# A change to a kernel

A Trainium2 kernel in Tile. Each change is traced through the code before it is run; then its result is given, and at the end why.

## The inputs

From the reference program:

~~~python
D_MODEL = 1024
BATCH = 1
SEQ = 256
DEPTH = 2
PLE_DIM = 256
EPS = 1e-6
ROPE_THETA = 10000.0
CONV_WIDTH = D_MODEL // 2
CONV_K = 3
ATT_HEADS = 8
ATT_HEAD_DIM = 64
ATT_WIDTH = ATT_HEADS * ATT_HEAD_DIM
IDX_HEADS = 8
IDX_DIM = 64
IDX_ROPE_DIM = 32
TOPK_MAX = 256
Q_BLOCK = 128
DN_HEADS = 8
DN_DK = 128
DN_DV = 128
DN_CONV_K = 4
DN_CHUNK = 64
D_FF = -(-8 * D_MODEL // (3 * 256)) * 256
EVEN_SPLITS = (CONV_WIDTH, CONV_WIDTH, CONV_WIDTH, ATT_WIDTH, ATT_WIDTH, ATT_WIDTH, IDX_HEADS * IDX_DIM, IDX_DIM, IDX_HEADS)
EVEN_IN = sum(EVEN_SPLITS)
EVEN_MIX = CONV_WIDTH + ATT_WIDTH
DN_QKV = 2 * DN_HEADS * DN_DK + DN_HEADS * DN_DV
ODD_SPLITS = (DN_QKV, DN_HEADS * DN_DV, DN_HEADS, DN_HEADS)
ODD_IN = sum(ODD_SPLITS)
ODD_MIX = DN_HEADS * DN_DV
N_EVEN = (DEPTH + 1) // 2
N_ODD = DEPTH // 2
GRID_W = 64
CTX_LEN = 256
MIX_WIDTH = D_MODEL
FOURIER_WIDTH = MIX_WIDTH // 4
N_FOURIER_HEADS = 4
FOURIER_HEAD_DIM = FOURIER_WIDTH // N_FOURIER_HEADS
HEAD_DIM = 128
def setup_inputs(seed=0):
    out = dict(first_inputs(seed))
    for name, value in second_inputs(seed + 1).items():
        if name != "x":
            out[name + "_2"] = value
    return out
def setup_inputs(seed=0):
    import zlib
    import numpy as np
    out = dict(_drawn_inputs(seed))
    spreads = {}
    factors = {'norm_mix_g': 3.418,
     'norm_ffn_g': 5.142,
     'ev_q_norm_g': 8.0,
     'ev_k_norm_g': 8.0,
     'ev_ik_ln_g': 7.858,
     'ev_ik_ln_b': 8.0,
     'od_a_log': 2.848,
     'od_o_norm_g': 8.0,
     'ple_post_norm_g': 4.436,
     'ple_norm_g': 8.0,
     'ctx_2': 4.733,
     'ada_b_2': 3.318,
     'norm1_g_2': 8.0,
     'norm2_g_2': 8.0,
     'pool_scale_2': 3.663,
     'q_norm_g_2': 8.0,
     'k_norm_g_2': 8.0}
    for name, (base, spread) in spreads.items():
        noise = np.random.default_rng([zlib.crc32(name.encode()), seed]).standard_normal(out[name].shape)
        drawn = base * np.exp(spread * noise) if base else spread * noise
        out[name] = __import__('jax').numpy.asarray(drawn.astype(out[name].dtype))
    for name, factor in factors.items():
        out[name] = (out[name] * factor).astype(out[name].dtype)
    return out
~~~

## The kernel

This version passes the check below. Parts that the changes do not touch are left out, as marked.

~~~python
import numpy as np
from contextlib import ExitStack
import concourse.bass as bass
import concourse.tile as tile
from concourse import mybir
F32 = mybir.dt.float32
F32R = mybir.dt.float32r
I32 = mybir.dt.int32
U32 = mybir.dt.uint32
AF = mybir.ActivationFunctionType
ALU = mybir.AluOpType
AX = mybir.AxisListType
PSUM = bass.MemoryType.PSUM
T = 256
D = 1024
KB = D // 128
# ... lines 17 to 21 left out
def const_arrays():
# ... lines 23 to 26 left out
    def pack(which, items):
        cols = [np.asarray(a, f).reshape(128, -1) for _, a in items]
        o = 0
        for (name, _), c in zip(items, cols):
            lay[name] = (which, o, c.shape[1])
            o += c.shape[1]
        out[which] = np.concatenate(cols, 1)
    pack("const_i", [("ident", np.eye(128))])
# ... lines 35 to 78 left out
    for name, m in (("cn", blk(cn)), ("sn", blk(sn)), ("csd", np.concatenate([cd, sd], 1)),
                    ("pool", np.concatenate([blk(pool[g]) for g in range(4)], 1)),
                    ("c2", blk(c2)), ("s2", blk(s2))):
        lay2[name] = (sum(c.shape[1] for c in cols), m.shape[1])
        cols.append(m)
# ... lines 84 to 89 stand in the diff
        self.nc = tc.nc
        self.I = I
        self.out = out
        self.dbg = dbg or {}
        self.stop = stop
# ... lines 95 to 97 left out
    def pool(self, name, bufs=1, space=None):
# ... lines 99 to 101 left out
    def ca(self, name):
        which, o, n = LAY_A[name]
        return self.ct[which][:, o:o + n]
    def const(self, which, pool, eng):
        self.ct[which] = t = pool.tile([128, CONSTS[which].shape[1]], F32, name=which)
        eng.dma_start(t, self.I[which])
    def bc(self, ap, n, off=0):
        return bass.AP(tensor=ap.tensor, offset=ap.offset + off, ap=[[0, 128], [1, n]])
    def ps(self, tag="x"):
        return self.psp.tile([128, 512], F32, tag=tag, name="ps_" + tag, bufs=self.psb[tag])
# ... lines 112 to 127 left out
    def wpieces(self, W, c0, n, k0=0, nk=KB):
        per = max(1, min(nk, 2048 // n))
        w = min(n, 512)
        for a in range(0, nk, per):
# ... lines 132 to 135 left out
            self.nc.sync.dma_start(v, W[r0:r0 + m * 128, c0:c0 + n].rearrange("(k p) n -> p k n", p=128))
# ... lines 137 to 149 left out
        mm = self.nc.tensor.matmul
        mm(out, ah, bh, start=start, stop=False)
        mm(out, ah, bl, start=False, stop=False)
        mm(out, al, bh, start=False, stop=stop)
    def gemm_tok(self, xT, W, c0, n, tag="a", k0=0, nk=KB, head=0, tail=0, ntb=2, first=0):
        acc = [self.ps(tag) for _ in range(ntb)]
        held = []
        def flush():
            for j in range(ntb):
                tb = (first + j) % ntb
                s = slice(tb * 128, tb * 128 + 128)
# ... lines 161 to 163 left out
        for k, _, h, l in self.wpieces(W, c0, n, k0, nk):
# ... lines 165 to 168 left out
    def gemm_feat(self, xT, W, c0, n, tag="a", nk=KB):
        mm = self.nc.tensor.matmul
        acc = [self.ps(tag) for _ in range((n + 255) // 256)]
        for k, _, h, l in self.wpieces(W, c0, n, 0, nk):
            for b in range(n // 128):
                s = slice(b * 128, b * 128 + 128)
# ... lines 175 to 179 left out
    def gemm_narrow(self, xT, W, c0, pool, name, tag=None):
        nc = self.nc
        p = self.ps("b")
        for k, _, h, l in self.wpieces(W, c0, 128):
# ... lines 184 to 186 left out
            nc.tensor.matmul(o, l, xT[0][:, k], start=False, stop=(k == KB - 1))
# ... lines 188 to 190 left out
        for tb in range(2):
            nc.tensor.transpose(p[:, tb * 128:(tb + 1) * 128], f[:, tb * 128:(tb + 1) * 128], self.ident)
# ... lines 193 to 198 left out
    def xt_tiles(self, nk=KB, tag="xT", pool=None, bufs=1):
# ... lines 200 to 225 left out
        for tb in range(2):
# ... lines 227 to 232 left out
    def norm_T(self, h, gsrc, fill=1, g=None):
        nc = self.nc
        g = g or self.gain_row(gsrc)
        xh, xl = self.xt_tiles(KB)
        for tb in range(2):
            r = self.tok_rstd(h, tb)
            s = slice(tb * 128, tb * 128 + 128)
            for kk in range(0, KB, 4):
                c = slice(kk * 128, kk * 128 + 512)
                x = self.wk.tile([128, 512], F32, tag="xn", name="xn", bufs=3)
                nc.vector.scalar_tensor_tensor(x, h[:, tb, c], r, g[:, c], op0=ALU.mult, op1=ALU.mult)
                p = self.ps("b")
                for j in range(4):
                    nc.tensor.transpose(p[:, j * 128:(j + 1) * 128], x[:, j * 128:(j + 1) * 128], self.ident)
# ... lines 247 to 254 left out
    def setup(self):
        nc = self.nc
        I = self.I
# ... lines 258 to 265 left out
        self.ident = self.ca("ident")
# ... lines 267 to 269 left out
    def setup_vec(self):
# ... lines 271 to 295 left out
        nc.tensor.transpose(p[:, 0:48], rows[:48], self.ident[:48, :48])
        nc.tensor.transpose(p[:, 96:192], rows2[:96], self.ident[:96, :96])
        nc.tensor.transpose(p[:, 192:208], rows3[:16], self.ident[:16, :16])
# ... lines 299 to 304 left out
    def rope_tables(self):
# ... lines 306 to 321 left out
        for tb in range(2):
# ... lines 323 to 329 left out
        for which, off in (("cos", 0.25), ("sin", 0.0)):
            n = c.tile([128, 2, 48], F32, name="n_" + which)
# ... lines 332 to 334 left out
            r = c.tile([128, 2, 48], F32, name="r_" + which)
# ... lines 336 to 338 left out
            if which == "cos":
                nc.vector.tensor_scalar(r, r, float(np.float32(np.pi / 2)), None, op0=ALU.add)
            nc.vector.tensor_scalar(r, r, 3.1415925, -3.1415925, op0=ALU.min, op1=ALU.max)
            t = c.tile([128, 2, 48], F32, name="t_" + which)
# ... lines 343 to 352 left out
        for qk in range(2):
            for tb in range(2):
                for hf in range(2):
                    a = slice(hf * 32, hf * 32 + 32)
                    b = slice((1 - hf) * 32, (1 - hf) * 32 + 32)
# ... lines 358 to 361 left out
        for tb in range(2):
# ... lines 363 to 376 left out
    def even_mixer(self):
        nc, I = self.nc, self.I
        W = I["ev_w_in"][0]
        with ExitStack() as es:
# ... lines 381 to 389 left out
            ident = self.ident
# ... lines 391 to 466 left out
            qT = at.tile([128, 4, 256], F32, name="qT")
# ... lines 468 to 492 left out
            for tb in range(2):
# ... lines 494 to 496 left out
                for hp in range(4):
# ... lines 498 to 501 left out
                    for j in range(2):
# ... lines 503 to 514 left out
                        pt = self.ps("b")
# ... lines 516 to 523 left out
                pv = po.rearrange("p (h q) -> p h q", q=128)
# ... lines 525 to 552 left out
    def odd_mixer(self):
        nc, I = self.nc, self.I
        W = I["od_w_in"][0]
        mm = nc.tensor.matmul
        V = nc.vector
        ident = self.ident
        H = 8
        with ExitStack() as es:
# ... lines 561 to 626 left out
            for c in range(2):
                acc = self.gemm_feat(xT, W, 1024 + c * 512, 512)
                for pr in range(2):
# ... lines 630 to 645 left out
                    pv = p.rearrange("p (b m c) -> p b m c", b=2, c=128)
# ... lines 647 to 673 left out
            U = big("U").rearrange("p (b m c) -> p b m c", b=2, c=128)
            for tb in range(2):
                ts = slice(tb * 128, tb * 128 + 128)
                for hf in range(2):
                    p = self.ps("b")
                    pv = p.rearrange("p (m c) -> p m c", c=128)
# ... lines 680 to 689 left out
            for q in range(4):
                s = slice(32 * q, 32 * q + 32)
# ... lines 692 to 697 left out
            def tiles(out, lh, rh):
                for m in range(16):
                    for q in range(4):
                        s = slice(32 * q, 32 * q + 32)
# ... lines 702 to 721 left out
            for m in range(16):
                for q in (0, 2):
                    s, s2_ = slice(32 * q, 32 * q + 32), slice(32 * q + 32, 32 * q + 64)
                    mm(p[s2_, m * 32:(m + 1) * 32], Um[s, m, s2_], E[s, m], start=True, stop=True)
            for q in (1, 3):
                s = slice(32 * q, 32 * q + 32)
                nc.scalar.copy(Wt[s].rearrange("p m c -> p (m c)"), p[s])
            p = self.ps("b")
            for m in range(16):
                for q in (0, 2):
                    s, s2_ = slice(32 * q, 32 * q + 32), slice(32 * q + 32, 32 * q + 64)
                    mm(p[s, m * 32:(m + 1) * 32], Wt[s2_, m], Dp[s2_, m], start=True, stop=True)
                mm(p[32:64, m * 32:(m + 1) * 32], Dp[32:64, m], Wt[32:64, m], start=True, stop=True)
            pv = p.rearrange("p (m c) -> p m c", c=32)
            for q in range(4):
                s = slice(32 * q, 32 * q + 32)
                V.tensor_copy(Um[s, :, s], Dp[s])
            for q in (0, 2):
                s, s2_ = slice(32 * q, 32 * q + 32), slice(32 * q + 32, 32 * q + 64)
                nc.scalar.mul(Um[s, :, s2_], pv[s], -1.0)
# ... lines 742 to 745 left out
            nc.scalar.mul(EW[32:64, :, 0:32], pv[32:64], -1.0)
            for hf in range(2):
                ms = slice(hf * 8, hf * 8 + 8)
                p = self.ps("b")
                pv = p.rearrange("p (m c) -> p m c", c=64)
                for j in range(8):
                    m = hf * 8 + j
                    mm(pv[64:128, j], Um[0:64, m, 64:128], EW[0:64, m], start=True, stop=True)
                nc.scalar.copy(EW[64:128, ms], pv[64:128])
                p = self.ps("b")
                pv = p.rearrange("p (m c) -> p m c", c=64)
                for j in range(8):
                    m = hf * 8 + j
                    mm(pv[0:64, j], EW[64:128, m], Um[64:128, m, 64:128], start=True, stop=True)
                nc.scalar.mul(Um[0:64, ms, 64:128], pv[0:64], -1.0)
                nc.gpsimd.memset(Um[64:128, ms, 0:64], 0.0)
            v = big("v").rearrange("p (b m c) -> p b m c", b=2, c=128)
            for c in range(2):
                acc = self.gemm_feat(xT, W, 2048 + c * 512, 512)
                for pr in range(2):
# ... lines 766 to 770 left out
                    for tb in range(2):
                        for b in range(2):
                            nc.tensor.transpose(p[:, (tb * 2 + b) * 128:(tb * 2 + b + 1) * 128],
                                                y[:, b, tb * 128:(tb + 1) * 128], ident)
                    nc.scalar.copy(v[:, :, h0:h0 + 2, :], p.rearrange("p (b m c) -> p b m c", b=2, c=128))
            qT = big("qT").rearrange("p (h t) -> p h t", t=256)
            ssq = at.tile([128, 2, 8], F32, name="ssq")
            for c in range(2):
                acc = self.gemm_feat(xT, W, c * 512, 512)
                for pr in range(2):
# ... lines 781 to 783 left out
                    nc.scalar.activation(qT[:, h0:h0 + 2], y, AF.Silu)
                    ssp = self.ps("b")
                    sumsq(qT[:, h0:h0 + 2], ssp, 0)
                    V.tensor_copy(ssq[:, :, h0:h0 + 2], ssp[:, :16].rearrange("p (b h) -> p b h", h=8)[:, :, :2])
                    p = self.ps("b")
                    pv = p.rearrange("p (b m c) -> p b m c", b=2, c=128)
                    for tb in range(2):
                        ts = slice(tb * 128, tb * 128 + 128)
                        for b in range(2):
                            mm(pv[:, tb, b], knT[:, h0 + b, ts], qT[:, h0 + b, ts], start=True, stop=True)
                    V.tensor_tensor(dec[:, :, h0:h0 + 2], pv, dec[:, :, h0:h0 + 2], op=ALU.mult)
# ... lines 795 to 799 left out
            for c in range(2):
                acc = self.gemm_tok(xT, W, 3072 + c * 512, 512)
# ... lines 802 to 805 left out
            yT = self.xt_tiles(KB)
            b4 = lambda a, h0: a[:, h0:h0 + 4, None].to_broadcast([128, 4, 128])
            u0, ud, S, u1 = (v4(t4(n)) for n in ("u0", "ud", "S", "u1"))
            for hf in range(2):
                hs = slice(hf * 4, hf * 4 + 4)
                def heads(lh, rh, tag="a", acc=None, start=True, stop=True):
                    p = acc if acc is not None else self.ps(tag)
                    pv = p.rearrange("p (m c) -> p m c", c=128)
                    for j in range(4):
                        last = mm(pv[:, j], lh(hf * 4 + j), rh(hf * 4 + j), start=start, stop=stop)
                    self.fill(1)
                    return pv
                pv = heads(lambda h: U[:, 0, h], lambda h: v[:, 0, h])
                V.tensor_tensor(u0[:, hs], pv, b4(beta[:, 0], hf * 4), op=ALU.mult)
                V.tensor_tensor(ud[:, hs], u0[:, hs], b4(ed0, hf * 4), op=ALU.mult)
                pv = heads(lambda h: kn[:, h], lambda h: ud[:, h])
                nc.scalar.copy(S[:, hs], pv)
                po = heads(lambda h: dec[:, 0, h], lambda h: u0[:, h])
                nc.scalar.copy(v[:, 0, hs], po)
                pv = heads(lambda h: knT[:, h, 128:256], lambda h: S[:, h])
                t = v4(t4("ud"))
                V.tensor_tensor(t[:, hs], pv, b4(eg1, hf * 4), op=ALU.mult)
                V.tensor_tensor(v[:, 1, hs], v[:, 1, hs], t[:, hs], op=ALU.subtract)
                pq = heads(lambda h: qT[:, h, 128:256], lambda h: S[:, h])
                pv = heads(lambda h: U[:, 1, h], lambda h: v[:, 1, h])
                V.tensor_tensor(u1[:, hs], pv, b4(beta[:, 1], hf * 4), op=ALU.mult)
                V.tensor_tensor(v[:, 1, hs], pq, b4(eg1, hf * 4), op=ALU.mult)
                pv = heads(lambda h: dec[:, 1, h], lambda h: u1[:, h])
                V.tensor_tensor(v[:, 1, hs], v[:, 1, hs], pv, op=ALU.add)
            sso = at.tile([128, 2, 8], F32, name="sso")
            fac = at.tile([128, 2, 8], F32, name="fac")
            for tb in range(2):
# ... lines 838 to 844 left out
                for hf in range(2):
                    hs = slice(hf * 4, hf * 4 + 4)
# ... lines 847 to 849 left out
                    for j in range(4):
                        nc.tensor.transpose(p[:, j * 128:(j + 1) * 128], v[:, tb, hf * 4 + j], ident)
                    ts = slice(tb * 128, tb * 128 + 128)
                    self.split_to(yT[0][:, hs, ts], yT[1][:, hs, ts], p.rearrange("p (m c) -> p m c", c=128))
            self.proj_out(yT, I["od_w_out"][0])
    def ffn(self, i):
# ... lines 856 to 859 left out
        with ExitStack() as es:
            fp = es.enter_context(self.tc.tile_pool(name=f"ffn{i}", bufs=2, side="right", reuse_waits="tile"))
            n = 256
            for c0 in range(0, FF, n):
                last = c0 + n == FF
                hT = self.xt_tiles(2, "hT", fp, 2)
                flat = lambda t: t.rearrange("p b t -> p (b t)")
                sg = fp.tile([128, 512], F32, tag="sg", name="sg", bufs=2)
                g, = self.gemm_feat(xT, wg, c0, n, tag="b")
                nc.scalar.activation(sg, g, AF.Silu)
                u, = self.gemm_feat(xT, wu, c0, n, tag="b")
                nc.vector.tensor_tensor(sg, sg, u, op=ALU.mult)
                self.split_to(flat(hT[0]), flat(hT[1]), sg)
                ps = list(self.wpieces(wd, 0, D, c0 // 128, 2))
# ... lines 874 to 876 left out
                for tb, (k, col, h, l) in order:
                    kk = c0 // 128 + k
                    ts = slice(tb * 128, tb * 128 + 128)
# ... lines 880 to 883 left out
    def ple(self, i):
        nc, I = self.nc, self.I
        with ExitStack() as es:
            pl = es.enter_context(self.tc.tile_pool(name=f"ple{i}", bufs=1, side="right", reuse_waits="tile"))
            xT = self.norm_T(self.h, I["ple_norm_g"][i])
            pt = pl.tile([128, 2, 256], F32, name="ptok")
            nc.scalar.dma_start(pt, I["p"][i, 0].rearrange("(b p) d -> p b d", p=128))
# ... lines 891 to 893 left out
            for k in range(2):
                p = self.ps("b")
                for tb in range(2):
                    nc.tensor.transpose(p[:, tb * 128:(tb + 1) * 128], pt[:, tb, k * 128:(k + 1) * 128], self.ident)
# ... lines 898 to 907 left out
            for c in range(2):
                acc = self.gemm_tok(xT, I["ple_w_gate"][i], c * 512, 512, head=4 - 4 * c, tail=4 * c)
                for tb in range(2):
                    s = slice(c * 512, c * 512 + 512)
                    sg = pl.tile([128, 512], F32, tag="sg", name="sg", bufs=2)
                    nc.scalar.activation(sg, acc[tb], AF.Sigmoid)
                    nc.vector.tensor_tensor(sg, sg, e[:, tb, s], op=ALU.mult)
                    self.resid(self.h, tb, c, sg)
    def ada(self, ap):
        nc, I = self.nc, self.I
        st = ap.tile([128, KB, 32], F32, name="adastat")
# ... lines 919 to 923 left out
        steps = [(i, g, c, k) for i in range(2) for g in range(3) for c in range(2) for k in range(KB)]
# ... lines 925 to 932 left out
        for n, (i, g, c, k) in enumerate(steps):
            bsrc = I["ada_b_2"][i]
            cs = slice(c * 256, c * 256 + 256)
# ... lines 936 to 942 left out
            for j in range(4):
                nc.tensor.matmul(p[32 * j:32 * j + 32, cs], st[:, k], tiles[n][:, j],
                                 start=(k == 0), stop=(k == KB - 1))
            if n + nbuf < len(steps):
                load(*steps[n + nbuf])
            if c == 1 and k == KB - 1:
                nc.vector.tensor_tensor(row, p, row, op=ALU.add)
                p = self.ps("f")
                for b in range(4):
                    nc.tensor.transpose(p[:, b * 128:(b + 1) * 128], row[:, b * 128:(b + 1) * 128], self.ident)
                pv = p.rearrange("p (b j r) -> p b j r", b=4, j=4)
                nc.vector.tensor_copy(self.modT[i][:, 4 * g:4 * g + 4].rearrange("p j b s -> p b j s"), pv[:, :, :, 0:2])
            yield
    def fill(self, n, after=None):
        with ExitStack() as es:
            if after is not None:
                es.enter_context(self.tc.issue_after(after.ins))
            for _ in range(n):
                if next(self.adaq, 0) == 0:
                    break
    def mod_vec(self, i, s, which):
# ... lines 964 to 971 stand in the diff
        return A, B
    def gate_rows(self, i, quads, which, t, pool):
        nc = self.nc
        mt = self.modT[i]
        c0 = 4 if which == 1 else 10
        for m in range(t.shape[1] // 512):
            p = self.ps("b")
            for b in range(4):
                L = pool.tile([128, 128], F32, tag="gl", name="gl", bufs=2)
                if len(set(quads)) == 1:
                    s, n = quads[0]
                    nc.vector.tensor_copy(L, mt[:, c0 + n + m, b, s:s + 1].to_broadcast([128, 128]))
                else:
                    for q, (s, n) in enumerate(quads):
                        nc.vector.tensor_copy(L[:, 32 * q:32 * q + 32],
                                              mt[:, c0 + n + m, b, s:s + 1].to_broadcast([128, 32]))
                nc.tensor.matmul(p[:, b * 128:(b + 1) * 128], L, self.ident, start=True, stop=True)
            nc.scalar.copy(t[:, m * 512:(m + 1) * 512], p)
    def mod_T(self, h, A, B, xT, s, wk):
        nc = self.nc
        for tb in range(2):
            r = self.tok_rstd(h, tb)
            t0 = s * 256 + tb * 128
            for kk in range(0, KB, 4):
                x = wk.tile([128, 512], F32, tag="xn", name="xn", bufs=2)
# ... lines 997 to 1001 left out
                for j in range(4):
                    nc.tensor.transpose(p[:, j * 128:(j + 1) * 128], x[:, j * 128:(j + 1) * 128], self.ident)
                tm = wk.tile([128, 512], F32, tag="modtmp", name="modtmp", bufs=2)
                for j in range(4):
                    k = kk + j
                    o, q = tm[:, j * 128:(j + 1) * 128], p[:, j * 128:(j + 1) * 128]
                    if j % 2:
                        nc.scalar.activation(o, q, AF.Identity, scale=A[:, k:k + 1], bias=B[:, k:k + 1])
                    else:
                        nc.vector.tensor_scalar(o, q, A[:, k:k + 1], B[:, k:k + 1], op0=ALU.mult, op1=ALU.add)
# ... lines 1012 to 1015 left out
        V = nc.vector
# ... lines 1017 to 1027 left out
        V.tensor_tensor(rv, rv, rb, op=ALU.mult)
# ... lines 1029 to 1038 left out
        V.tensor_tensor(dst, dst, t2, op=ALU.add)
    def mix2(self, i, res):
        nc, I = self.nc, self.I
        mm = nc.tensor.matmul
        V = nc.vector
        ident = self.ident
        W = I["w_in_2"][i]
        st = [0, 1] if i == 0 else [0]
        ns = len(st)
        AB = [self.mod_vec(i, s, 1) for s in range(2)]
        with ExitStack() as es:
            P = lambda n: es.enter_context(self.tc.tile_pool(name=f"{n}{i}", bufs=1, reuse_waits="tile"))
# ... lines 1051 to 1053 left out
            late = self.late = P("mixl")
# ... lines 1055 to 1059 left out
            hl = lambda name: [xtp.tile([128, KB, 512], F32R, tag="x" + c, name=name + c) for c in "hl"]
            xT = hl("xT")
            self.mod_T(res[1], *AB[1], xT, 1, wk)
            g2 = late.tile([128, 2, 128], F32, name="qkg2")
# ... lines 1064 to 1077 left out
            self.mod_T(res[0], *AB[0], xT, 0, wk)
# ... lines 1079 to 1092 left out
            acc = self.gemm_tok(xT, W, 1024, 512, ntb=4, head=4, tail=4, first=2)
# ... lines 1094 to 1097 left out
            qT = at.tile([128, 4, ns * 256], F32, name="qT2")
            acc = self.gemm_tok(xT, W, 512, 512, ntb=2 * ns, head=4, tail=4)
# ... lines 1100 to 1102 left out
            for tb in range(4):
# ... lines 1104 to 1106 left out
                for h in range(2):
                    nc.tensor.transpose(p[:, h * 128:(h + 1) * 128], kt[:, h], ident)
# ... lines 1109 to 1111 left out
            acc = [self.ps("a") for _ in range(ns)]
            fo = [acc[(b * w) // 512][:, (b * w) % 512:(b * w) % 512 + w] for b in range(2)]
            for k, _, h, l in self.wpieces(W, 0, 256):
                for b in range(2):
                    s = slice(b * 128, b * 128 + 128)
# ... lines 1117 to 1119 left out
                    mm(fo[b], l[:, s], xT[0][:, k, :w], start=False, stop=(k == KB - 1), skip_group_check=True)
            for b in range(2):
                nc.scalar.copy(FT[:, b], fo[b])
            for tb in range(2 * ns):
# ... lines 1124 to 1126 left out
                for h in range(4):
                    nc.tensor.transpose(p[:, h * 128:(h + 1) * 128], qt[:, h], ident)
                nc.scalar.copy(qT[:, :, tb * 128:(tb + 1) * 128], p.rearrange("p (h t) -> p h t", h=4))
            Pt = at.tile([128, 2 * ns, 256], F32, name="Pt")
            acc = self.gemm_tok(xT, W, 256, 256, ntb=2 * ns)
# ... lines 1132 to 1140 stand in the diff
                    k0 = 256 * s
                    nkb = 4 - 2 * s
                    nk = 128 * nkb
                    pT = at.tile([128, 4, 256], F32, tag="pT2", name="pT2", bufs=2)
                    for tb in range(2):
                        p = self.ps("a")
                        mm(p[:, :nk], qT[:, h, k0 + tb * 128:k0 + (tb + 1) * 128], kTa[:, kv, k0:512], start=True, stop=True)
# ... lines 1148 to 1156 left out
                        for kb in range(nkb):
                            nc.tensor.transpose(p[:, kb * 128:(kb + 1) * 128], pr[:, kb * 128:(kb + 1) * 128], ident)
# ... lines 1159 to 1191 left out
            for a in range(2):
                pm = cload("pool", 1024, 1024 * a).rearrange("p (k n) -> p k n", k=4)
                p = self.ps("a")
                for j in range(2):
                    q = slice(64 * j, 64 * j + 64)
# ... lines 1197 to 1202 left out
            for a in range(2):
                p = self.ps("f")
                for j in range(2):
                    q = slice(64 * j, 64 * j + 64)
                    mm(p[q, :w], wp[q, a], dT[q, a], start=True, stop=True)
                yp = wk.tile([128, 512], F32, tag="xn", name="yp", bufs=2)[:, :w]
# ... lines 1209 to 1211 left out
            self.G2 = self.cst2.tile([128, 512], F32, tag="G2", name="G2", bufs=1)
            self.gate_rows(i, [(0, 0), (1, 0), (0, 1), (1, 1)] if i == 0 else [(0, 0), (0, 1)] * 2, 2, self.G2, late)
            gr = [wk.tile([128, D], F32, name=f"gr{s}") for s in st]
            for s in st:
                self.gate_rows(i, [(s, 0)] * 4, 1, gr[s], late)
            AB2, wA, lb = self.rt
            self.pl = pl = self.ps("f")
            for c in range(2):
                acc = self.gemm_tok(mT, I["w_out_2"][i], c * 512, 512, ntb=2 * ns, tail=4, head=4 * c)
                hT = [wk.tile([128, 4, 256], F32, tag="modtmp", name="hTr", bufs=2) for s in st]
                for n in range(2 * ns):
                    s, tb = divmod(n, 2)
                    sl = slice(c * 512, c * 512 + 512)
                    t = wk.tile([128, 512], F32, tag="xn", name="ot", bufs=2)
# ... lines 1226 to 1228 left out
                    for j in range(4):
                        nc.tensor.transpose(p[:, j * 128:(j + 1) * 128],
                                            res[s][:, tb, c * 512 + j * 128:c * 512 + (j + 1) * 128], ident)
# ... lines 1232 to 1236 left out
                for s in st:
                    for j in range(4):
                        mm(pl[32 * j:32 * j + 32, s * 256:(s + 1) * 256], wA[:, 4 * c + j].rearrange("p s e -> p (s e)"),
                           hT[s][:, j], start=(c == 0 and s == 0), stop=(c == 1), skip_group_check=True)
# ... lines 1241 to 1249 stand in the diff
        for s in range(ns):
            p = self.ps("f")
            for k in range(KB):
                L = self.late.tile([128, 128], F32, tag="gl", name="gl", bufs=2)
# ... lines 1254 to 1259 stand in the diff
        mm = nc.tensor.matmul
        ns = len(res)
        AB, wA, lb = self.rt
        n16 = 16 * ns
        with ExitStack() as es:
# ... lines 1265 to 1286 left out
            for tb in range(2):
                o = ex[:, tb * ns:(tb + 1) * ns]
                V.tensor_tensor(o, o, lb, op=ALU.add)
# ... lines 1290 to 1298 left out
            for tb in range(2):
                nc.tensor.transpose(pa[:n16, tb * 128:(tb + 1) * 128],
                                    ex[:, tb * ns:(tb + 1) * ns].rearrange("p s e -> p (s e)"), self.ident)
# ... lines 1302 to 1306 left out
            for r in range(4):
                c = slice(8 * r, 8 * r + 8)
# ... lines 1309 to 1319 left out
            oh = [[mp.tile([128, 2, w], F32, name=f"oh{s}_{w}") for w in (128, 384)] for s in range(ns)]
# ... lines 1321 to 1323 left out
            for n, c in enumerate((slice(0, 128), slice(128, 512))):
                for s in range(ns):
                    for tb in range(2):
                        V.tensor_scalar(oh[s][n][:, tb], pp[s][:, c],
                                        self.ca("iotap")[:, tb:tb + 1], r4[:, tb, s:s + 1] if ns == 1 else None,
                                        op0=ALU.is_equal, **({"op1": ALU.mult} if ns == 1 else {}))
            R = []
            for s in range(ns):
                xn = res[s]
                if ns == 2:
                    xn = mp.tile([128, 2, D], F32, name=f"xn{s}")
                    for tb in range(2):
                        if tb:
                            nc.scalar.activation(xn[:, tb], res[s][:, tb], AF.Copy, scale=r4[:, tb, s:s + 1])
                        else:
                            V.tensor_scalar(xn[:, tb], res[s][:, tb], r4[:, tb, s:s + 1], None, op0=ALU.mult)
                R.append({"A": AB[s][0], "B": AB[s][1], "xn": xn, "oh": oh[s]})
            p = self.ps("b")
            for q in range(4):
                o = p[32 * q:32 * q + 32]
                mm(o[:, :n16], ix, self.ident[:n16, :n16], start=True, stop=True)
                mm(o[:, n16:2 * n16], g, self.ident[:n16, :n16], start=True, stop=True)
# ... lines 1346 to 1350 left out
            for q in range(4):
                o = slice(32 * q, 32 * q + 32)
# ... lines 1353 to 1357 left out
        return R, igq
    def expert_order(self, ns):
        return [n + str(j) for j in range(4) for n in "gu"] + [f"d{j}" for j in ((0, 1, 2, 3) if ns == 2 else (0, 2, 1, 3))]
    def expert_tile(self, i, ns, n, ring):
        if (i, n) in self.early:
            return self.early[i, n]
        nm = self.expert_order(ns)[n % 12]
# ... lines 1365 to 1371 stand in the diff
        if self.pre and n < self.npre:
            self.early[1, n] = self.expert_tile(1, 1, n, [self.pre])
    def moe(self, i, res, nbs, ring):
        nc, I, V = self.nc, self.I, self.nc.vector
        mm = nc.tensor.matmul
        ns = len(res)
        M = 32 * ns
        step = 4 // ns
        with ExitStack() as es:
            pools = {"W": self.raw, "P": self.pre}
# ... lines 1382 to 1384 left out
            mp = self.wk = es.enter_context(self.tc.tile_pool(name=f"moe{i}", bufs=1, reuse_waits="tile"))
            G2 = self.G2
            R, igq = self.route(i, res, mp)
            mp = es.enter_context(self.tc.tile_pool(name=f"exp{i}", bufs=1, reuse_waits="tile"))
            if ns == 1:
                pacc = [[self.ps("a") for n in range(2)] for tb in range(2)]
            XS = None
            for e in range(16):
                if e % 4 == 0:
                    XS = [mp.tile([128, 4, M], F32, tag="XS", name="XS", bufs=KB) for _ in range(KB)]
                ex = e % 4
                def gather(k0):
                    if ex or k0 >= KB:
                        return
                    p = self.ps("b")
                    pv = p.rearrange("p (k s c) -> p k s c", s=ns, c=128)
                    for j in range(step):
# ... lines 1402 to 1408 stand in the diff
                        for s in range(ns):
                            pj = pv[:, j, s].rearrange("p (e s) -> p e s", s=32)
                            o, A, B = XS[k][:, :, 32 * s:32 * s + 32], R[s]["A"][:, k:k + 1], R[s]["B"][:, k:k + 1]
                            if (j + s) % 2:
                                nc.scalar.activation(o, pj, AF.Identity, scale=A, bias=B)
                            else:
                                V.tensor_scalar(o, pj, A, B, op0=ALU.mult, op1=ALU.add)
# ... lines 1416 to 1418 left out
                if ns == 2:
                    pg = [self.ps("a") for _ in range(2)]
                    for k in range(KB):
                        if k % step == 0:
                            gather(k + step)
                        for n in range(2):
                            c = slice(n * 512, n * 512 + 512)
                            mm(pg[n][0:64], XS[k][:, ex], wt[f"g{k // 2}"][:, k % 2, c], start=(k == 0), stop=(k == 7))
                            mm(pg[n][64:128], XS[k][:, ex], wt[f"u{k // 2}"][:, k % 2, c], start=(k == 0), stop=(k == 7))
                    pt = self.ps("b")
                    for n in range(2):
                        sg = mp.tile([64, 512], F32, tag="sge", name="sge", bufs=1)
                        nc.scalar.activation(sg, pg[n][0:64], AF.Silu)
# ... lines 1432 to 1438 stand in the diff
                    py = self.ps("b")
                    for k in range(KB):
                        for n in range(2):
                            mm(py[64 * n:64 * n + 64], hv[:, k], wt[f"d{k // 2}"][:, k % 2, n * 512:n * 512 + 512],
# ... lines 1443 to 1445 left out
                    for n in range(2):
                        for s in (1, 0):
                            q = slice(64 * n + 32 * s, 64 * n + 32 * s + 32)
                            V.tensor_tensor(Y[s][32 * ex:32 * ex + 32, n * 512:(n + 1) * 512], py[q], G2[q], op=ALU.mult)
                    if ex == 3:
                        for s in (1, 0):
                            S = mp.tile([128, 256], F32, tag="Se", name="Se", bufs=2)
# ... lines 1453 to 1455 left out
                            for tb in range(2):
                                for n in range(2):
                                    po = self.ps("a" if e == 15 and s else "b")
                                    c = slice(n * 512, n * 512 + 512)
# ... lines 1460 to 1465 left out
                else:
                    pg = self.ps("b")
                    for k in range(KB):
                        if k % step == 0:
                            gather(k + step)
                        for q in range(4):
                            c = slice((q % 2) * 512, (q % 2) * 512 + 512)
                            w = wt[("g" if q < 2 else "u") + str(k // 2)]
                            mm(pg[32 * q:32 * q + 32], XS[k][:, ex], w[:, k % 2, c], start=(k == 0), stop=(k == 7))
                    sg = mp.tile([128, 512], F32, tag="sge", name="sge", bufs=1)[:64]
                    nc.scalar.activation(sg, pg[0:64], AF.Silu)
# ... lines 1477 to 1483 stand in the diff
                    py = self.ps("b")
                    for j in range(4):
                        for q in range(4):
                            n, kh = q % 2, q // 2
# ... lines 1488 to 1491 left out
                    for n in range(2):
                        S = mp.tile([128, 256], F32, tag=f"Se{n}", name="Se", bufs=1)
# ... lines 1494 to 1503 left out
    def run(self):
        with self.es:
            self.setup()
            nc = self.nc
            hd = lambda n, t=None: self.dump(n, [(self.h if t is None else t)[:, tb] for tb in range(2)])
# ... lines 1509 to 1514 left out
            if not skip:
                with self.work("p1"):
                    self.even_mixer(); hd("h_mix0")
                    self.ffn(0); hd("h_ffn0")
                    self.ple(0); hd("h_ple0")
                    self.odd_mixer(); hd("h_mix1")
                    self.setup2()
                    self.ffn(1); hd("h_ffn1")
                    self.ple(1); hd("h_ple1")
# ... lines 1524 to 1527 left out
                nc.sync.dma_start(self.out[0].rearrange("(b p) d -> p b d", p=128), self.h)
                return
            if skip:
                self.setup2()
# ... lines 1532 to 1543 stand in the diff
        self.const("const_c", c, nc.scalar)
        self.ctxp = ExitStack()
        cp = self.ctxp.enter_context(self.tc.tile_pool(name="ctx", bufs=1, reuse_waits="tile"))
        self.ctx = cp.tile([128, 2, D], F32, name="ctxres")
        nc.sync.dma_start(self.ctx, self.I["ctx_2"][0].rearrange("(b p) d -> p b d", p=128))
        self.stats(self.ctx)
    def work(self, name):
        es = ExitStack()
        P = lambda n, b: es.enter_context(self.tc.tile_pool(name=name + n, bufs=b, side="right", reuse_waits="tile"))
# ... lines 1553 to 1561 left out
        "od_w_out", "ffn_w_gate", "ffn_w_up", "ffn_w_down", "ple_w_proj", "ple_post_norm_g", "ple_norm_g",
        "ple_w_gate", "c_2", "ctx_2", "c_ctx_2", "ada_w_2", "ada_b_2", "norm1_g_2", "norm2_g_2", "w_in_2",
        "w_fourier_2", "w_pool_2", "pool_scale_2", "q_norm_g_2", "k_norm_g_2", "w_out_2", "w_router_2", "w_gate_2",
        "w_up_2", "w_down_2"]
_OUTS = [((1, 256, 1024), "float32")]
# ... lines 1567 to 1573 stand in the diff
        if a.dtype.kind in "iu":
            a = a.astype(np.int64)
        arrays[f"in_{name}_dram"] = a
        args[name] = nc.dram_tensor(f"in_{name}_dram", a.shape, mybir.dt.from_np(a.dtype), kind="ExternalInput").ap()
    outs = []
# ... lines 1579 to 1585 left out
~~~

## The check

Each version is built for the chip and then run in the instruction-level simulator with its race detector on. The run must end, and the outputs must be finite and agree with the reference within bounds. A version can fail by a data race, a semaphore race, a deadlock, NaN or inf, wrong values, a read of memory that it has not written, or a refusal by the build. The simulator fills memory that was never written with NaN and refuses most reads of bytes that still belong to an earlier tile. Tile gives a tile its slot at its first write; tiles of one tag take their slots in the order in which the code first writes them, while other ready work may be reordered; a deadlock over slots is found when the kernel is built.

## Change 1, to the kernel above

~~~diff
--- before.py
+++ after.py
@@ -84,6 +84,9 @@
     out["const_b"] = np.concatenate(cols, 1)
     return out, lay, lay2
 CONSTS, LAY_A, LAY_B = const_arrays()
+def pair(k):
+    o = 256 * (k // 2) + k % 2
+    return slice(o, o + 255, 2)
 class Kern:
     def __init__(self, tc, I, out, dbg=None, stop=None):
         self.tc = tc
@@ -964,8 +967,8 @@
         mt = self.modT[i]
         o = 0 if which == 1 else 6
         g = self.vec("norm1_g_2" if which == 1 else "norm2_g_2", i)
-        A = self.cst2.tile([128, 8], F32, name=f"A{i}{s}{which}")
-        B = self.cst2.tile([128, 8], F32, name=f"B{i}{s}{which}")
+        AB = self.cst2.tile([128, 2, 8], F32, name=f"AB{i}{s}{which}")
+        A, B = AB[:, 0], AB[:, 1]
         v2 = lambda t: t.rearrange("p (a b) -> p a b", a=2)
         self.nc.vector.scalar_tensor_tensor(v2(A), mt[:, o + 2:o + 4, :, s], 1.0, v2(g), op0=ALU.add, op1=ALU.mult)
         self.nc.vector.tensor_copy(v2(B), mt[:, o:o + 2, :, s])
@@ -1132,9 +1135,8 @@
             for tb in range(2 * ns):
                 nc.scalar.copy(Pt[:, tb], acc[tb])
             mT = hl("mT")
-            self.prefetch()
-            self.prefetch()
-            self.prefetch()
+            for _ in range(4):
+                self.prefetch()
             for h in range(4):
                 kv = h // 2
                 for s in st:
@@ -1241,9 +1243,9 @@
     def route_prep(self, i, ns):
         nc, V, c = self.nc, self.nc.vector, self.cst2
         AB = [self.mod_vec(i, s, 2) for s in range(ns)]
-        wr = c.tile([128, KB, 16], F32, tag="wr", name="wr", bufs=1)
+        wr = self.late.tile([128, KB, 16], F32, tag="wr", name="wr", bufs=1)
         nc.scalar.dma_start(wr, self.I["w_router_2"][i].rearrange("(k p) e -> p k e", p=128))
-        wA = c.tile([128, KB, 2, 16], F32, tag="wA", name="wA", bufs=1)
+        wA = self.late.tile([128, KB, 2, 16], F32, tag="wA", name="wA", bufs=1)
         for s in range(2):
             V.tensor_tensor(wA[:, :, s], wr, AB[s % ns][0][:, :, None].to_broadcast([128, KB, 16]), op=ALU.mult)
         lb = c.tile([128, 2, 16], F32, tag="lb", name="lb", bufs=1)[:, :ns]
@@ -1254,6 +1256,26 @@
                 V.tensor_copy(L, AB[s][1][:, k:k + 1].to_broadcast([128, 128]))
                 nc.tensor.matmul(p[:, :16], L, wr[:, k], start=(k == 0), stop=(k == KB - 1))
             V.tensor_copy(lb[:, s], p[:, :16])
+        m = 16 * ns
+        q = self.late.tile([128, 2, 2, 8], F32, tag="abq", name="abq", bufs=1)[:, :ns]
+        for s in range(ns):
+            for a in range(2):
+                nc.gpsimd.tensor_copy(q[:, s, a], AB[s][a])
+        p = self.ps("f")
+        nc.tensor.transpose(p[:m, :128], q.rearrange("p s a k -> p (s a k)"), self.ident)
+        qT = self.late.tile([32, 128], F32, tag="abqT", name="abqT", bufs=1)[:m]
+        V.tensor_copy(qT, p[:m, :128])
+        p = self.ps("f")
+        for h in range(2):
+            for k in range(2):
+                nc.tensor.matmul(p[64 * h:64 * h + 64, k * m:(k + 1) * m], qT[:, k:127 + k:2], self.ident[:m, :m],
+                                 start=True, stop=True)
+        pv = p[:, :2 * m].rearrange("p (k s a t h) -> p h s a t k", k=2, s=ns, a=2, h=2)
+        for h in range(2):
+            o = slice(64 * h, 64 * h + 64)
+            for s in range(ns):
+                for a in range(2):
+                    V.tensor_copy(AB[s][a][o].rearrange("p (t k) -> p t k", k=2), pv[o, h, s, a])
         self.rt = (AB, wA, lb)
     def route(self, i, res, mp):
         nc, V = self.nc, self.nc.vector
@@ -1365,7 +1387,7 @@
         W = self.I[{"g": "w_gate_2", "u": "w_up_2", "d": "w_down_2"}[nm[0]]]
         w = ring[n % len(ring)].tile([128, 2048], F32, tag="w", name="w").rearrange("p (k n) -> p k n", n=D)
         o = int(nm[1]) * 256
-        self.nc.sync.dma_start(w, W[i, n // 12, o:o + 256].rearrange("(k p) n -> p k n", p=128))
+        self.nc.sync.dma_start(w, W[i, n // 12, o:o + 256].rearrange("(p k) n -> p k n", k=2))
         return w
     def prefetch(self):
         n = len(self.early)
@@ -1402,7 +1424,7 @@
                         k = k0 + j
                         for s in range(ns):
                             for tb in range(2):
-                                mm(pv[:, j, s], R[s]["xn"][:, tb, k * 128:(k + 1) * 128], R[s]["oh"][e > 0][:, tb, max(0, e * 32 - 128):][:, :128],
+                                mm(pv[:, j, s], R[s]["xn"][:, tb, pair(k)], R[s]["oh"][e > 0][:, tb, max(0, e * 32 - 128):][:, :128],
                                    start=(tb == 0), stop=(tb == 1))
                     for j in range(step):
                         k = k0 + j
@@ -1432,7 +1454,7 @@
                         V.tensor_tensor(sg, sg, pg[n][64:128], op=ALU.mult)
                         for j in range(4):
                             k = 4 * n + j
-                            nc.tensor.transpose(pt[:, k * 64:(k + 1) * 64], sg[:, j * 128:(j + 1) * 128],
+                            nc.tensor.transpose(pt[:, k * 64:(k + 1) * 64], sg[:, pair(j)],
                                                 self.ident[:64, :64])
                     V.tensor_copy(hT, pt)
                     hv = hT.rearrange("p (k s) -> p k s", s=64)
@@ -1477,7 +1499,7 @@
                     V.tensor_tensor(sg, sg, pg[64:128], op=ALU.mult)
                     pt = self.ps("b")
                     for j in range(4):
-                        nc.tensor.transpose(pt[:, j * 64:(j + 1) * 64], sg[:, j * 128:(j + 1) * 128],
+                        nc.tensor.transpose(pt[:, j * 64:(j + 1) * 64], sg[:, pair(j)],
                                             self.ident[:64, :64])
                     V.tensor_copy(hT[:, :256], pt[:, :256])
                     hv = hT[:, :256].rearrange("p (j n s) -> p n j s", n=2, s=32)
@@ -1532,12 +1554,12 @@
             both = [self.h, self.ctx]
             self.pre, self.early = None, {}
             self.mix2(0, both); hd("xmix0"); hd("cmix0", self.ctx)
-            self.moe(0, both, (8, 5), "b" * 5 + "W" * 4 + "a" * 8); hd("x0"); hd("c0", self.ctx)
-            self.npre = 2
+            self.moe(0, both, (8, 5, 2), "b" * 5 + "W" * 4 + "a" * 8 + "c" * 2); hd("x0"); hd("c0", self.ctx)
+            self.npre = 4
             self.pre = self.es.enter_context(self.tc.tile_pool(name="pre", bufs=self.npre, side="right", reuse_waits="tile"))
             self.mix2(1, both); hd("xmix1")
             self.ctxp.close()
-            self.moe(1, both[:1], (1,) * 16, "PPabcWdefghijkWWWlmnop"); hd("x1")
+            self.moe(1, both[:1], (1,) * 16, "PPPPabcWdefghijkWWWlmnop"); hd("x1")
     def setup2(self):
         nc = self.nc
         c = self.cst2 = self.es.enter_context(self.tc.tile_pool(name="cst2", bufs=1, reuse_waits="tile"))
@@ -1567,7 +1589,7 @@
 def kernel(**inputs):
     import concourse.bacc as _bacc
     from concourse.bass_utils import run_bass_kernel_spmd as _run
-    nc = _bacc.Bacc("TRN2", target_bir_lowering=False, num_devices=1)
+    nc = _bacc.Bacc("TRN2", target_bir_lowering=False, num_devices=1, dynamic_dma_scratch_size=1024)
     arrays, args = {}, {}
     for name in _INS + list(CONSTS):
         a = np.ascontiguousarray(CONSTS[name] if name in CONSTS else inputs[name])
~~~

### Trace

1. Hunks in order.
- `pair(k)`: a stride-2 slice helper.
- `mod_vec`: A and B become halves of one [128,2,8] tile in `cst2`.
- `mix2`: four `prefetch()` calls instead of three.
- `route_prep`: `wr` and `wA` move from `cst2` to `late`. New code follows: tiles `abq` and `abqT`, two `ps("f")` banks, a transpose, four matmuls, and copies back into AB.
- `expert_tile`: the weight view becomes `(p k) n`.
- `moe`: the gather's stationary columns and both hidden transposes use `pair`.
- `run`: a third pool of 2 with ring "c"*2; `npre` goes from 2 to 4, with a PPPP ring.
- `kernel`: DMA scratch is set to 1024.

2. `pair`, by hand. k=0 gives slice(0,255,2): columns 0..254, 128 of them. k=3 gives 257..511. k=7 gives slice(769,1024,2), last column 1023. All fit in D=1024. For `pair(j)` inside a 512-wide `sg`, j=3 ends at 511. So slot (k,p) holds feature 256*(k//2)+2p+k%2, and every feature appears once.

3. Do gate/up weights agree with that order? `W[i, n // 12, o:o + 256].rearrange("(p k) n -> p k n", k=2)` puts row o+2p+k' at [p,k'], with o=256*int(nm[1]). The matmul pairs `XS[k]` with `wt[f"g{k // 2}"][:, k % 2, c]`: row 256*(k//2)+2p+k%2. This is the gathered feature exactly, for ns=2 and for `w[:, k % 2, c]` alike. The DMA sides are both [128,2,1024], 8 KiB contiguous per partition on each side.

4. Down weights. For ns=2, k=4n+j and the transposed row is hidden 512n+256*(j//2)+2p+j%2. With k//2=2n+j//2 this equals 256*(k//2)+2p+k%2, which `d{k//2}[:, k % 2]` holds. For ns=1, `sg` carries n on partition groups 32n, and `hv` is indexed by (n,j), the same feature. The lines that select the d tile there (1488 to 1491) are left out; the unchanged choice of k=4·half+j would match. Output columns are the n axis of W and are not permuted, so G2 and the residual stay in order.

5. A and B must now carry the permuted order for `XS`. At the new code, `q[:, s, a]` copies A and B, so q[p,(s a kk)] = value at feature 128kk+p. The slice `[:, :ns]` of [128,2,2,8] is contiguous, so the row width is m=16·ns: 32 or 16. The transpose writes p[:m,:128] and `qT` takes it, all m rows written.

6. Matmul: `qT[:, k:127+k:2]` is slice(0,127,2) or slice(1,128,2), 64 columns each. With the identity as moving operand, out[64h+i, k*m+r] = qT[r,2i+k]. The destination reads pv with kk=2t+h: value at feature 128(2t+h)+2i+k = 256t+128h+2i+k. The target is column 2t+k on partition 64h+i, whose wanted feature is 256t+2(64h+i)+k. These are equal. In the rearrange, t is inferred as 2m/(2·ns·2·2)=4. Source and destination are both [64,4,2].

7. Could the `start=True` flags lose data? The Trainium skill's PSUM page says first_mm clears bits, not data, across the bank and the written quadrants. The k=1 matmul clears bits of k=0's columns, but nothing accumulates on them afterwards, so the values survive. h=0 covers quadrants 0-1 and h=1 covers 2-3, with the same row tile (operands start at partition 0). Output 32 columns of 512 fits one bank.

8. Operand rules. GpSimd copies SBUF to SBUF only, with no PSUM operand. VectorE reads one PSUM input and writes SBUF at 0 or 64. `self.ident[:m, :m]` starts on partition 0, like qT. Stride-2 fp32 slices are plain element steps on the free dimension. Legal.

9. Is AB overwritten too early? Old-order readers are `wA`, the `L` copies giving `lb`, and the q copies; all precede the write-back in the code, and tile access history orders the write after them across engines. The second write-back source is p, not AB, so no copy reads a half-permuted A. Does something later want the old order? `AB2` in `mix2` has no printed use; `pl` uses `wA`, which already carries A. `route` hands `AB[s][0]` and `[1]` to R, used in the gather in the new order.

10. `wA` in `late`: its printed reader, the `pl` matmul, sits inside `mix2`, where `late` is open. `route` unpacks `wA` too, with no printed use after the pool ends; its left-out lines are not visible. `wr` is read only in `route_prep`.

11. Slots. Could the two extra "f" banks block? Each is an allocation after the previous one's reader: `lb` copy, then transpose/`qT` copy, then matmuls/copies. `pl` takes its "f" slot after `self.rt` is read, hence after `route_prep`. None of the new tiles is held while a successor on its tag is needed.

12. Prefetch: `len(self.early)` runs 0..3, guarded by `n < self.npre`, taking four slots of a four-slot pool; in `mix2(0)` `self.pre` is None and the calls do nothing. The ring "PPPPabcWdefghijkWWWlmnop" counts 4+3+1+8+3+5=24, and 192 tiles make eight rounds. P repeats at n+24, n+25.. in order after its earlier user. For moe(0) the ring is 5+4+8+2=19, with a=8, b=5, c=2 matching (8,5,2). The pool-making lines 1382 to 1384 are left out; sixteen pools already reach letter p.

13. Space. Two more 8 KiB tiles add 16384 bytes in each moe. Freed: scratch 16384−1024=15360, and from `cst2` 512+1024=1536, sum 16896. AB takes 64 bytes, as A plus B did. So each moe gains 512 bytes of room. In `mix2(1)`: +16384, `late` +512+1024+128+512=2176, minus 16896, so +1664 bytes, where ns=1 halves tiles such as `qT2` and `Pt`. The total cannot be formed. The scratch serves only descriptors for GpSimd-issued DMAs; the printed transfers use sync and scalar. Any GpSimd DMA would be in left-out lines.

14. Weighing: the permutation is consistent through gather, weights, scales and both transposes. The riskiest new access is the in-place write `V.tensor_copy(AB[s][a][o]...)`, closed by the pv index with kk=2t+h and by the ordering after the q copies. What remains is unseen space in `mix2(1)` and the small scratch, either of which would be a build refusal. The forecast is a pass.

Verdict before the run: it passes the check (chance of passing: 83 in 100).

### Result

The version passed the check. It also gave the right result on a Trainium2 chip.

## Why change 1 passed

A near version was refused by the build:

~~~text
ValueError: Not enough space for pool "exp1" with 10 kb per partition, max_allocated=0 in MemoryType.SB. There was 9.9375 kb per partition left
  Pool allocated at kernel.py:1410
  line 1605, in kernel: body(tc, args, outs[0])
  line 1581, in body: Kern(tc, I, out, dbg, stop).run()
  line 1527, in run: with self.es:
~~~

From that version to this one (the hunks that bear on the fault; 2 others are left out):

~~~diff
--- before.py
+++ after.py
@@ -1245,7 +1244,7 @@
         nc, V, c = self.nc, self.nc.vector, self.cst2
         AB = [self.mod_vec(i, s, 2) for s in range(ns)]
-        wr = c.tile([128, KB, 16], F32, tag="wr", name="wr", bufs=1)
+        wr = self.late.tile([128, KB, 16], F32, tag="wr", name="wr", bufs=1)
         nc.scalar.dma_start(wr, self.I["w_router_2"][i].rearrange("(k p) e -> p k e", p=128))
-        wA = c.tile([128, KB, 2, 16], F32, tag="wA", name="wA", bufs=1)
+        wA = self.late.tile([128, KB, 2, 16], F32, tag="wA", name="wA", bufs=1)
         for s in range(2):
             V.tensor_tensor(wA[:, :, s], wr, AB[s % ns][0][:, :, None].to_broadcast([128, KB, 16]), op=ALU.mult)
@@ -1270,12 +1269,13 @@
         for h in range(2):
             for k in range(2):
-                nc.tensor.transpose(p[64 * h:64 * h + 64, k * m:(k + 1) * m], qT[:, k:127 + k:2], self.ident[:m, :m])
-        pq = c.tile([128, 2, 2, 8], F32, tag="abp", name="abp", bufs=1)[:, :ns]
+                nc.tensor.matmul(p[64 * h:64 * h + 64, k * m:(k + 1) * m], qT[:, k:127 + k:2], self.ident[:m, :m],
+                                 start=True, stop=True)
+        pv = p[:, :2 * m].rearrange("p (k s a t h) -> p h s a t k", k=2, s=ns, a=2, h=2)
         for h in range(2):
             o = slice(64 * h, 64 * h + 64)
-            for k in range(2):
-                V.tensor_copy(pq[o].rearrange("p s a (t k) -> p (s a) t k", k=2)[:, :, :, k],
-                              p[o, k * m:(k + 1) * m].rearrange("p (v t h) -> p v t h", t=4, h=2)[:, :, :, h])
-        self.rt = ([(pq[:, s, 0], pq[:, s, 1]) for s in range(ns)], wA, lb)
+            for s in range(ns):
+                for a in range(2):
+                    V.tensor_copy(AB[s][a][o].rearrange("p (t k) -> p t k", k=2), pv[o, h, s, a])
+        self.rt = (AB, wA, lb)
     def route(self, i, res, mp):
         nc, V = self.nc, self.nc.vector
@@ -1555,10 +1555,10 @@
             self.pre, self.early = None, {}
             self.mix2(0, both); hd("xmix0"); hd("cmix0", self.ctx)
-            self.moe(0, both, (8, 5), "b" * 5 + "W" * 4 + "a" * 8); hd("x0"); hd("c0", self.ctx)
-            self.npre = 2
+            self.moe(0, both, (8, 5, 2), "b" * 5 + "W" * 4 + "a" * 8 + "c" * 2); hd("x0"); hd("c0", self.ctx)
+            self.npre = 4
             self.pre = self.es.enter_context(self.tc.tile_pool(name="pre", bufs=self.npre, side="right", reuse_waits="tile"))
             self.mix2(1, both); hd("xmix1")
             self.ctxp.close()
-            self.moe(1, both[:1], (1,) * 16, "PPabcWdefghijkWWWlmnop"); hd("x1")
+            self.moe(1, both[:1], (1,) * 16, "PPPPabcWdefghijkWWWlmnop"); hd("x1")
     def setup2(self):
         nc = self.nc
@@ -1590,5 +1590,5 @@
     import concourse.bacc as _bacc
     from concourse.bass_utils import run_bass_kernel_spmd as _run
-    nc = _bacc.Bacc("TRN2", target_bir_lowering=False, num_devices=1)
+    nc = _bacc.Bacc("TRN2", target_bir_lowering=False, num_devices=1, dynamic_dma_scratch_size=1024)
     arrays, args = {}, {}
     for name in _INS + list(CONSTS):
~~~

The tightest place that a run shows is space in SBUF when pool `exp1` opens. The near version was refused there: 10 KiB asked, 9.9375 KiB left, so 64 bytes short.

Its `route_prep` kept a further tile, `pq = c.tile([128, 2, 2, 8], F32, tag="abp"...)`, 128 bytes per partition in `cst2`, which lives on through `moe`. The present version writes the permuted factors back with `V.tensor_copy(AB[s][a][o]...)` and needs no `abp`. It also takes `wr` (512 bytes) and `wA` (1024) from `self.late`, which `exp1` no longer pays for.

The larger `pre` pool adds two 8192-byte tiles, 16384. `dynamic_dma_scratch_size=1024` likely frees 15360, reading it as bytes against the SBUF page's 16 KiB. From the near version the sum is 128 + 1536 + 15360 − 16384 = 640 bytes gained; less the 64 missing, about 576 stay free. No run separates these shares.

Writing in place is sound: `wA`, `lb` and the `abq` copies read the old order earlier in the code, and Tile orders the later write after them. The index `h s a t k` puts feature 256t+128h+2i+k where `pair(k)` wants it. The rule on space comes from the message.

The trace in hindsight. The forecast was right. Step 13 decided the space question: it found 16896 bytes freed against 16384 added, 512 gained per moe, and the recount agrees. It did not add that the total was tight to tens of bytes, which only the message shows. Steps 5, 6 and 9 close the in-place permutation. Step 4 rested on the left-out choice of the down tile, step 10 on the unseen lines of `route`, step 12 on the left-out pool lines, and step 13 left the total in `mix2(1)` and the small scratch open. The pass settles that both fit and that the values agree; the chip run gave the right result too.

To carry over. When a change adds even a small tile to a pool that outlives the phase, count its bytes at the fullest later pool; here 128 bytes in `cst2` left `exp1` 64 short, and writing in place with short-lived scratch in `late` avoided it.
